# A change to a kernel

A Trainium2 kernel in raw Bass. Each change is traced through the code before it is run; then its result is given, and at the end why.

## The inputs

From the reference program:

~~~python
D_MODEL = 1024
BATCH = 1
SEQ = 256
DEPTH = 2
DEC_BATCH = 8
DEC_SEQ = 16
PAST_LEN = 256
CHUNK = 64
N_META = 16
HEAD_DIM = 64
N_HEADS_A = D_MODEL // (2 * HEAD_DIM)
N_HEADS_B = D_MODEL // (2 * HEAD_DIM)
N_KV_B = 2
GROUP_B = N_HEADS_B // N_KV_B
WINDOW = 128
WINDOW_CHUNKS = WINDOW // CHUNK
Q_BLOCK = 128
D_FF = 2816
N_EXPERTS = 8
TOP_K = 2
MOE_FF = 1408
EPS = 1e-6
NEG = -1e30
WIDTH_A = N_HEADS_A * HEAD_DIM
WIDTH_B = N_HEADS_B * HEAD_DIM
KV_WIDTH_B = N_KV_B * HEAD_DIM
OFF_QA = 0
OFF_KA = OFF_QA + WIDTH_A
OFF_VA = OFF_KA + WIDTH_A
OFF_FA = OFF_VA + WIDTH_A
OFF_QB = OFF_FA + N_HEADS_A
OFF_KB = OFF_QB + WIDTH_B
OFF_VB = OFF_KB + KV_WIDTH_B
IN_COLS = OFF_VB + KV_WIDTH_B
N_DENSE = (DEPTH + 1) // 2
N_MOE = DEPTH // 2
kernel_name = 'hybrid_fox_swa_stream_step'
_drawn_inputs = setup_inputs
def setup_inputs(seed: int = 0) -> dict:
    key = jax.random.key(seed)
    ks = jax.random.split(key, 28)
    f32 = jnp.float32
    def nrm(k, shape, scale=1.0):
        return jax.random.normal(k, shape, f32) * scale
    swa_rows = min(WINDOW, PAST_LEN)
    return {
        'x_prompt': nrm(ks[0], (BATCH, SEQ, D_MODEL)),
        'x_sample': nrm(ks[1], (DEC_BATCH, DEC_SEQ, D_MODEL)),
        'cache_fox_k': nrm(ks[2], (DEPTH, DEC_BATCH, PAST_LEN, N_HEADS_A, HEAD_DIM)),
        'cache_fox_v': nrm(ks[3], (DEPTH, DEC_BATCH, PAST_LEN, N_HEADS_A, HEAD_DIM)),
        'cache_fox_logf': jax.nn.log_sigmoid(2.0 + nrm(ks[4], (DEPTH, DEC_BATCH, PAST_LEN, N_HEADS_A))),
        'cache_swa_k': nrm(ks[5], (DEPTH, DEC_BATCH, swa_rows, N_KV_B, HEAD_DIM)),
        'cache_swa_v': nrm(ks[6], (DEPTH, DEC_BATCH, swa_rows, N_KV_B, HEAD_DIM)),
        'meta_tokens': nrm(ks[7], (N_META, D_MODEL)),
        'g_attn': 1.0 + nrm(ks[8], (DEPTH, D_MODEL), 0.05),
        'w_in': nrm(ks[9], (DEPTH, D_MODEL, IN_COLS), D_MODEL ** -0.5),
        'b_f': 2.0 + nrm(ks[10], (DEPTH, N_HEADS_A), 0.1),
        'qn_a': 1.0 + nrm(ks[11], (DEPTH, HEAD_DIM), 0.05),
        'kn_a': 1.0 + nrm(ks[12], (DEPTH, HEAD_DIM), 0.05),
        'qn_b': 1.0 + nrm(ks[13], (DEPTH, HEAD_DIM), 0.05),
        'kn_b': 1.0 + nrm(ks[14], (DEPTH, HEAD_DIM), 0.05),
        'sinks': nrm(ks[15], (DEPTH, N_HEADS_B)),
        'w_out': nrm(ks[16], (DEPTH, D_MODEL, D_MODEL), D_MODEL ** -0.5),
        'g_ffn': 1.0 + nrm(ks[17], (DEPTH, D_MODEL), 0.05),
        'w_gate': nrm(ks[18], (N_DENSE, D_MODEL, D_FF), D_MODEL ** -0.5),
        'w_up': nrm(ks[19], (N_DENSE, D_MODEL, D_FF), D_MODEL ** -0.5),
        'w_down': nrm(ks[20], (N_DENSE, D_FF, D_MODEL), D_FF ** -0.5),
        'w_router': nrm(ks[21], (N_MOE, D_MODEL, N_EXPERTS), D_MODEL ** -0.5),
        'b_router': nrm(ks[22], (N_MOE, N_EXPERTS), 0.01),
        'we_gate': nrm(ks[23], (N_MOE, N_EXPERTS, D_MODEL, MOE_FF), D_MODEL ** -0.5),
        'we_up': nrm(ks[24], (N_MOE, N_EXPERTS, D_MODEL, MOE_FF), D_MODEL ** -0.5),
        'we_down': nrm(ks[25], (N_MOE, N_EXPERTS, MOE_FF, D_MODEL), MOE_FF ** -0.5),
    }
def setup_inputs(seed=0):
    import zlib
    import numpy as np
    out = dict(_drawn_inputs(seed))
    spreads = {}
    factors = {'sinks': 2.748}
    for name, (base, spread) in spreads.items():
        noise = np.random.default_rng([zlib.crc32(name.encode()), seed]).standard_normal(out[name].shape)
        drawn = base * np.exp(spread * noise) if base else spread * noise
        out[name] = jnp.asarray(drawn.astype(out[name].dtype))
    for name, factor in factors.items():
        out[name] = (out[name] * factor).astype(out[name].dtype)
    return out
~~~

## The kernel

This version passes the check below. Parts that the changes do not touch are left out, as marked.

~~~python
from contextlib import ExitStack
import numpy as np
import concourse.bass as bass
from concourse import mybir
ALU = mybir.AluOpType
ACT = mybir.ActivationFunctionType
F32 = mybir.dt.float32
F32R = mybir.dt.float32r
U32 = mybir.dt.uint32
I32 = mybir.dt.int32
AX_X = mybir.AxisListType.X
P = 128
DEPTH = 2
D = 1024
KD = D // P
HD = 64
# ... lines 17 to 20 left out
T = TP + TSM
PAST = 256
CHUNK = 64
H = 8
# ... lines 25 to 43 left out
NT = TM // P
# ... lines 45 to 114 left out
NTAB_ATT = TO["tris"][0]
NTAB_NORM = TO["cumtri"][0]
def unit_plan():
    units = []
    for l in range(DEPTH):
        for pr in range(NPAIR):
            for kind in ("swa", "fox"):
                for s in range(2):
                    units.append(dict(l=l, kind=kind, pr=pr, what="sample", h2=0, s=s, rows=128,
                                      keys=384 if kind == "fox" else 256, d0=DS + 256 * s))
                units[-1]["last_sample"] = True
                if l < DEPTH - 1:
                    units.append(dict(l=l, kind=kind, pr=pr, what="meta", h2=0, q0=0, k0=0, rows=64, keys=NMETA, d0=DM,
                                      tiles=[(0, 0, NMETA)]))
                for h2 in range(2):
                    units.append(dict(l=l, kind=kind, pr=pr, what="prompt", h2=h2, q0=16, k0=0, rows=128, keys=144, d0=DA,
                                      tiles=[(1, 16, P), (0, 0, NMETA)]))
                for h2 in range(2):
                    if kind == "fox":
                        units.append(dict(l=l, kind=kind, pr=pr, what="prompt", h2=h2, q0=144, k0=0, rows=128, keys=TP,
                                          tiles=[(1, 16, P), (2, 144, P), (0, 0, NMETA)]))
                    else:
# ... lines 137 to 145 stand in the diff
UNITS = unit_plan()
BY_LAYER = [[u for u in UNITS if u["l"] == l] for l in range(DEPTH)]
def unit_groups(units):
    groups = []
    for u in units:
        mate = groups and len(groups[-1]) == 1 and u["what"] != "meta" and groups[-1][0]["what"] == u["what"] \
            and groups[-1][0].get("q0") == u.get("q0") and groups[-1][0]["g"] == u["g"]
        if mate:
            groups[-1].append(u)
        else:
            groups.append([u])
    return groups
GROUPS = [unit_groups(x) for x in BY_LAYER]
NG = 2 * NPAIR
NCOL = NPAIR * 3 + 1
COLS = [8, 9, 0, 4, 10, 1, 5, 11, 2, 6, 12, 3, 7]
XNF = 4
CBODY = 6
LOOP0, LOOP1 = CBODY, 3 * CBODY
OUTS_PER_LAYER = 17
SQ_PER_LAYER = 2 * KD + NCOL
LAG = 4
# ... lines 168 to 188 left out
def build(nc, xT, params, w_vf, w_col, w_o, w_gu, w_d, w_egu, w_ed0, w_ed1, w_r, ck_fox, cv_fox, clf,
          ck_swa, cv_swa, tables, o_kfox, o_vfox, o_lf, o_kswa, o_vswa, o_y):
    with ExitStack() as ctx:
# ... lines 192 to 195 left out
        bank = [ctx.enter_context(nc.psum_tensor(f"bank{i}", [P, 512], F32)) for i in range(8)]
# ... lines 197 to 204 left out
        def place(name, o, shape, dt=F32):
            n = int(np.prod(shape[1:]))
            assert o + n <= AREA, (name, o + n)
# ... lines 208 to 214 left out
        assert (MRAW - RAW) * PIECE <= 2 * KD * T
# ... lines 216 to 230 left out
        small = sb("small", [P, 32])
# ... lines 232 to 235 left out
        aT, _ = place("aT", 0, [P, KD, T])
        (qk, qbd, v_tok, vb_tok, NFp, NFs, clf_sb, lbd, kc, vc, ksw, vsw, nf_pmt, osm) = ([None] * DEPTH for _ in range(14))
        for l in range(DEPTH):
# ... lines 239 to 252 left out
            osm[l], _o = place(f"osm{l}", _o, [P, 256])
# ... lines 254 to 263 left out
        ctk, _ = place("ctk", _o, [P, NT, D])
# ... lines 265 to 268 left out
        yo, _ = place("yo", _o, [P, NT, D])
# ... lines 270 to 330 left out
        exp_ready, den_ready, recipd_ready, norm_ready = (sem(x) for x in (
            "exp_ready", "den_ready", "recipd_ready", "norm_ready"))
        probT_done, probT_copied, av_done, y_copied = (sem(x) for x in (
            "probT_done", "probT_copied", "av_done", "y_copied"))
        h_added = sem("h_added")
        nf_stored, nfs_loaded, nfp_loaded = (sem(x) for x in ("nf_stored", "nfs_loaded", "nfp_loaded"))
        osm_copied, osT_done, sH_ready, s_copied = (sem(x) for x in ("osm_copied", "osT_done", "sH_ready", "s_copied"))
        silu_ready, hid_ready = sem("silu_ready"), sem("hid_ready")
        h_added2 = sem("h_added2")
        ctT_done, ctk_stored = sem("ctT_done"), sem("ctk_stored")
        logits_done, memv_ready, pos_done, route = sem("logits_done"), sem("memv_ready"), sem("pos_done"), sem("route")
        cnt_ready = sem("cnt_ready")
        oneh_ready, oneh_used, sidx_ready = sem("oneh_ready"), sem("oneh_used"), sem("sidx_ready")
        iota_ready, empty_ready = sem("iota_ready"), sem("empty_ready")
        gidx_ready, didx_ready, xg_loaded, xgT_done = (sem(x) for x in ("gidx_ready", "didx_ready", "xg_loaded", "xgT_done"))
        msilu_ready, mh_ready, mhT_done = sem("msilu_ready"), sem("mh_ready"), sem("mhT_done")
        my_copied, my_stored = ([sem(f"{x}{hf}") for hf in range(2)] for x in ("my_copied", "my_stored"))
        y12_loaded = [[sem(f"y12_loaded{hf}{x}") for x in range(NT)] for hf in range(2)]
        hT_done, y_half, y_ready, y_out = (sem(x) for x in ("hT_done", "y_half", "y_ready", "y_out"))
        SB = [6, 2, 5, 4]
        def probT_of(n):
            return probT[:, n % 4, :] if n % 4 < 3 else sq[:, 0, 0:384]
        block = ctx.enter_context(nc.Block())
        last_of_g = {u["g"]: u["n"] for u in UNITS if u.get("last")}
        last_sample_of_g = {u["g"]: u["n"] for u in UNITS if u.get("last_sample")}
        def pair_tile(g):
# ... lines 357 to 362 stand in the diff
                return par[0:u["rows"], PC["sink"] + x:PC["sink"] + x + 1]
            return t[0:u["rows"], x:x + 1]
        def nsink_col(u):
            return sink_col(u, nsink)
        groups = [[0, 1], [2, 3, 4], [5, 6, 7], [8, 9, 10]]
        def count(c, it, per):
            return c if it is None else it * per + c
        def landing(p):
            m = p - AT["moe"]
            if m >= 0 and m % MRAW >= RAW:
                return raw_more[:, m % MRAW - RAW, 0:WIDTH[p]]
            return raw[:, (AT["moe"] + m % MRAW if m >= 0 else p) % RAW, 0:WIDTH[p]]
        def split_high(p, it=None, per=0):
            w, m = WIDTH[p], p - AT["moe"]
            if m >= 0:
                nc.scalar.wait_ge(moe_full[m % MRAW], count(16 * (m // MRAW + 1), it, 16 * (per // MRAW)))
            else:
                nc.scalar.wait_ge(raw_full[p % RAW], count(16 * (p // RAW + 1), it, 16 * (per // RAW)))
            if p >= SPL:
                nc.scalar.wait_ge(piece_done, count(p - SPL + 1, it, per))
            nc.scalar.activation(WH[:, p % SPL, 0:w], landing(p), ACT.Copy).then_inc(hi_ready, 1)
        def split_low(p, it=None, per=0):
# ... lines 385 to 392 left out
        def _(sp):
# ... lines 394 to 401 left out
            for l in range(DEPTH):
# ... lines 403 to 431 left out
                for pr in range(NPAIR):
                    prev = last_sample_of_g[max(l * NG + 2 * pr - 1, 0)]
# ... lines 434 to 459 left out
            def load_moe(src, m, it=None):
# ... lines 461 to 463 left out
                elif m >= RAW:
# ... lines 465 to 501 left out
        def _(pool):
# ... lines 503 to 511 left out
            for l in range(DEPTH):
# ... lines 513 to 533 left out
                def finish(x):
                    c = COLS[x]
                    pool.wait_ge(col_done, l * NCOL + x + 1)
                    if c < 4 or c > 8:
                        dst = qbd[l][:, c if c < 4 else c - 5, :].rearrange("p (b h q) -> p b h q", b=BS, h=2)
                        for h2 in range(2):
                            last = nc.gpsimd.tensor_copy(
                                dst[64 * h2:64 * h2 + 64, :, h2, :],
                                qk[l][64 * h2:64 * h2 + 64, c, TP:T].rearrange("p (b q) -> p b q", b=BS))
                        last.then_inc(qbd_ready, 1)
                    elif c < 8:
                        pool.dma_start(o_kfox[l, c - 4], qk[l][:, c, :]).then_inc(out_done, 16)
                    else:
                        pool.dma_start(o_kswa[l], qk[l][:, c, :]).then_inc(out_done, 16)
                add_eps(0)
                add_eps(1)
                for x, c in enumerate(COLS):
                    if x + 2 < NCOL:
                        if x and (COLS[x - 1] < 4 or COLS[x - 1] > 8):
                            pool.wait_ge(qbd_ready, 8 * l + sum(y < 4 or y > 8 for y in COLS[:x]))
                        add_eps(x + 2)
                    pool.wait_ge(sqe_ready, l * NCOL + min(x + 3, NCOL))
                    if x < NCOL - 2:
                        finish(x)
                pool.wait_ge(sqe_ready, (l + 1) * NCOL)
# ... lines 559 to 572 stand in the diff
                pool.wait_ge(didx_ready, n + 1)
                pool.sem_inc(pool_passed, 1)
                for hf in range(2):
                    pool.wait_ge(my_copied[hf], n + 1)
                    pool.sem_inc(pool_passed, 1)
                    nc.gpsimd.indirect_dma_start(
                        out=y_rows[hf][:, :], out_offset=bass.IndirectOffsetOnAxis(ap=didx[:, 0:1], axis=0),
                        in_=yev[:, 512 * hf:512 * hf + 512], in_offset=None, bounds_check=2 * TM, oob_is_err=False
                        ).then_inc(my_stored[hf], 16)
                for hf in range(2):
                    pool.wait_ge(my_stored[hf], n * 16 + 16)
                    pool.sem_inc(pool_passed, 1)
            def gather(e, n):
                if not isinstance(e, int):
                    pool.wait_ge(xgT_done, n * 2)
                    pool.sem_inc(pool_passed, 1)
                nc.gpsimd.tensor_copy(gidx[:, 0:1], slot_tok[:, bass.ds(e, 1)]).then_inc(gidx_ready, 1)
                pool.wait_ge(gidx_ready, n + 1)
                pool.sem_inc(pool_passed, 1)
                nc.gpsimd.indirect_dma_start(
                    out=xg[:, :], out_offset=None, in_=c_rows[:, :],
                    in_offset=bass.IndirectOffsetOnAxis(ap=gidx[:, 0:1], axis=0)).then_inc(xg_loaded, 16)
# ... lines 595 to 614 left out
        def _(pe):
# ... lines 616 to 642 left out
            def may_score(u):
                n, l, pr = u["n"], u["l"], u["pr"]
                fox = u["kind"] == "fox"
                qc, kk = (pr, 4 + pr) if fox else (9 + pr, 8)
                at = max(COLS.index(qc), COLS.index(kk))
                pe.wait_ge(col_done, l * NCOL + at + 1)
                if n >= 4:
                    pe.wait_ge(exp_ready, n - 3)
                if u["what"] == "sample":
                    if fox:
# ... lines 653 to 656 left out
            def scores(u):
                n, l, pr, rows, keys = u["n"], u["l"], u["pr"], u["rows"], u["keys"]
                S = bank[SB[n % 4]]
                fox = u["kind"] == "fox"
                qc, kk = (pr, 4 + pr) if fox else (9 + pr, 8)
                if u["what"] == "prompt":
                    h0, q0, k0 = 64 * u["h2"], u["q0"], u["k0"]
                    last = mm(S[0:rows, 0:keys], qk[l][h0:h0 + 64, qc, q0:q0 + rows], qk[l][h0:h0 + 64, kk, k0:k0 + keys],
                              start=True, stop=True)
                elif u["what"] == "meta":
                    for h2 in range(2):
                        h0 = 64 * h2
                        last = mm(S[32 * h2:32 * h2 + 32, 0:keys], qk[l][h0:h0 + 64, qc, 0:32], qk[l][h0:h0 + 64, kk, 0:keys],
                                  start=True, stop=True)
                else:
                    s = u["s"]
                    past = PAST if fox else 128
                    d = pr if fox else 4 + pr
                    mm(S[:, past:past + P], qbd[l][:, d, 128 * s:128 * s + 128], qk[l][:, kk, TP:T], start=True, stop=True)
                    for b4 in range(4):
                        b = 4 * s + b4
                        keysT = kc[l][:, 256 * b:256 * b + 256] if fox else ksw[l][:, 128 * b:128 * b + 128]
                        last = mm(S[32 * b4:32 * b4 + 32, 0:past], qbd[l][:, d, 32 * b:32 * b + 32], keysT,
                                  start=True, stop=True, tile_position=(0, 32 * b4))
# ... lines 681 to 687 stand in the diff
                tiles = u["tiles"] if u["what"] != "sample" else [(None, c, P) for c in range(0, keys, P)]
                for i, (_, c, w) in enumerate(tiles):
                    last = nc.tensor.transpose(PT[0:w, P * i:P * i + rows], prob[0:rows, n % 4, c:c + w],
                                               ident[0:rows, 0:rows])
                last.then_inc(probT_done, 1)
            def may_weigh(u):
                n = u["n"]
                pe.wait_ge(probT_copied, n + 1)
                if u["g"] and u["g"] != UNITS[n - 1]["g"]:
                    pe.wait_ge(s_copied, u["g"])
                if u["g"] and UNITS[n - 1].get("last_sample"):
                    pe.wait_ge(y_copied, u["g"])
            def av_prompt(group):
                tiles = group[0]["tiles"]
                for i, (t, _, w) in enumerate(tiles):
                    for u in group:
                        h0, q0 = 64 * u["h2"], u["q0"]
                        values = v_tok[u["l"]] if u["kind"] == "fox" else vb_tok[u["l"]]
                        c0 = 128 * u["pr"] if u["kind"] == "fox" else 0
                        last = mm(bank[0][h0:h0 + 64, q0:q0 + P], values[0:w, t, c0 + h0:c0 + h0 + 64],
                                  probT_of(u["n"])[0:w, P * i:P * i + P], start=(i == 0), stop=(i == len(tiles) - 1))
                        if i == len(tiles) - 1:
                            last.then_inc(av_done, 1)
            def av_meta(u):
                values = v_tok[u["l"]] if u["kind"] == "fox" else vb_tok[u["l"]]
                c0 = 128 * u["pr"] if u["kind"] == "fox" else 0
# ... lines 714 to 718 left out
            def av_sample(u):
                l, pr, s = u["l"], u["pr"], u["s"]
                fox = u["kind"] == "fox"
                pT = probT_of(u["n"])
                values = v_tok[l] if fox else vb_tok[l]
                c0 = 128 * pr if fox else 0
                nk = 3 if fox else 2
                if fox:
# ... lines 727 to 729 left out
                for i in range(nk - 1):
                    for b4 in range(4):
                        b = 4 * s + b4
                        vals = vc[l][:, (2 * b + i) * 128:(2 * b + i) * 128 + 128] if fox else vsw[l][:, 128 * b:128 * b + 128]
# ... lines 734 to 737 left out
            def samples_T(g):
                pe.wait_ge(osm_copied, g + 1)
                for s in range(2):
                    last = nc.tensor.transpose(bank[1][:, 256 + 128 * s:256 + 128 * s + 128], osm[l][:, 128 * s:128 * s + 128], ident)
                last.then_inc(osT_done, 1)
            for l in range(DEPTH):
                for i in range(4):
# ... lines 745 to 752 left out
                    for x, (t0, r) in enumerate(QT):
# ... lines 754 to 760 left out
                        if i == 3 and x == 0:
                            pe.wait_ge(sq_used, l * SQ_PER_LAYER + KD)
                            for y, (s0, _) in enumerate(QT):
# ... lines 764 to 779 left out
                def head_mean(x):
# ... lines 781 to 784 left out
                    elif x == 0:
# ... lines 786 to 803 left out
                groups_l = GROUPS[l]
                NU, u0 = len(BY_LAYER[l]), BY_LAYER[l][0]["n"]
                waiting = []
                for j in range(len(groups_l) + 3):
                    new = groups_l[j] if j < len(groups_l) else []
# ... lines 809 to 811 left out
                    elif j == 1:
                        pe.wait_ge(colroot_ready, (l + 1) * NCOL)
                    elif j == 2:
                        pe.wait_ge(col_done, (l + 1) * NCOL - 1)
                    elif j == 4:
                        pe.wait_ge(col_done, (l + 1) * NCOL)
                    for u in new:
                        may_score(u)
                    for u in new:
# ... lines 821 to 823 left out
                    if 0 <= j - 2 < len(groups_l):
                        for u in groups_l[j - 2]:
                            transposes(u)
                    if j >= 3:
                        old = groups_l[j - 3]
                        for u in old:
                            may_weigh(u)
                        if old[0]["what"] == "prompt":
                            av_prompt(old)
                        elif old[0]["what"] == "meta":
# ... lines 834 to 838 left out
                    reach = new[-1]["n"] if new else u0 + NU + 2 * (j - len(groups_l)) + 1
                    if waiting and reach >= waiting[0]["n"] + LAG + 4:
                        samples_T(waiting.pop(0)["g"])
                assert not waiting
# ... lines 843 to 887 left out
            def rows_of(i):
                t0, r = TT[i]
                for hf in range(2):
                    if i == 1:
                        pe.wait_ge(h_added, DEPTH * KD - 1 + hf)
                    elif i == 2:
# ... lines 894 to 991 left out
        def _(act):
            A = nc.scalar.activation
            def square(i, src):
                if i >= 2:
                    act.wait_ge(sq_used, i - 1)
                A(sq[:, i % 2, :], src, ACT.Square).then_inc(sq_ready, 1)
            def norm_square(l, w, k):
                if w:
                    act.wait_ge(h_added, l * KD + k + 1)
                elif l:
                    act.wait_ge(h_added2, (l - 1) * KD + k + 1)
                square(l * SQ_PER_LAYER + (KD + NCOL) * w + k, hT[:, k, :])
            def part_high(i, k):
                g0 = PC["g_ffn" if i % 2 else "g_attn"]
                A(aH[(i + 1) // 2][:, k, :], hT[:, k, :], ACT.Copy, scale=par[:, g0 + k:g0 + k + 1]).then_inc(aH_ready, 1)
# ... lines 1007 to 1014 left out
            for l in range(DEPTH):
# ... lines 1016 to 1019 left out
                A(rtc[:, :, :].rearrange("p t e -> p (t e)"), bank[0][:, 400:400 + 4 * E], ACT.Sqrt, bias=eps_col[:, 0:1]
# ... lines 1021 to 1023 left out
                for i, (t0, r) in enumerate(QT):
                    A(v_tok[l][0:r, i, 0:VHALF], bank[i][0:r, 0:VHALF], ACT.Copy, scale=rsc[0:r, i, 0:1]).then_inc(va_copied, 1)
                split_high(v + 3 + SPL)
                act.wait_ge(za_ready, l + 1)
                A(le[:, :, :], le[:, :, :], ACT.Exp, scale=-1.0).then_inc(ze_ready, 1)
                act.wait_ge(ze_ready, l + 1)
                A(le[:, :, :], le[:, :, :], ACT.Ln, bias=1.0).then_inc(zl_ready, 1)
                def head_root(x):
# ... lines 1032 to 1034 left out
                    A(rt[:, x % 2, :], bank[4 + x % 2][:, 0:T], ACT.Sqrt).then_inc(colroot_ready, 1)
# ... lines 1036 to 1043 left out
                head_root(NCOL - 1)
                def exps(u):
                    n, rows, keys = u["n"], u["rows"], u["keys"]
                    nm = small[0:rows, 4 + n % 4:5 + n % 4]
                    act.wait_ge(negmax_ready, n + 1)
                    if n >= 4:
                        act.wait_ge(probT_done, n - 3)
                    if u["kind"] == "swa":
                        A(small[0:rows, 16 + n % 4:17 + n % 4], sink_col(u), ACT.Exp, bias=nm)
                    A(prob[0:rows, n % 4, 0:keys], bank[SB[n % 4]][0:rows, 0:keys], ACT.Exp, bias=nm, scale=-1.0,
                      accum_out=small[0:rows, 8 + n % 4:9 + n % 4]).then_inc(exp_ready, 1)
                def copy_T(u):
                    n, rows, keys = u["n"], u["rows"], u["keys"]
                    act.wait_ge(probT_done, n + 1)
                    if n >= 4:
                        act.wait_ge(av_done, n - 3)
                    PT = bank[3 if n % 2 else 7]
                    if keys < P:
                        last = A(probT_of(n)[0:keys, 0:rows], PT[0:keys, 0:rows], ACT.Copy)
                    else:
                        w = -(-keys // P) * P
                        last = A(probT_of(n)[:, 0:w], PT[:, 0:w], ACT.Copy)
# ... lines 1066 to 1072 stand in the diff
                    for h2 in range(2):
                        last = A(aH[l][64 * h2:64 * h2 + 64, pair_tile(g), TP:T].rearrange("p (b q) -> p b q", b=BS),
                                 smp[64 * h2:64 * h2 + 64, :, h2, :], ACT.Copy)
                    last.then_inc(sH_ready, 1)
                def take_prompt(g):
# ... lines 1078 to 1094 stand in the diff
                    if AT["wo", l] + m + SPL < len(WIDTH):
                        split_high(AT["wo", l] + m + SPL)
                    norm_square(l, 1, m)
                    if l < DEPTH - 1:
                        part_high(2 * l + 1, m)
                if l % 2 == 0:
                    act.wait_ge(mean_done, 3)
                    A(rt[:, 0, :], bank[6][:, 0:T], ACT.Sqrt, bias=eps_col[:, 0:1]).then_inc(root_ready, 1)
                    def chunk(c, it=None):
                        p = AT["gu"] + 2 * c
                        split_high(p + SPL, it, 2 * CBODY)
                        act.wait_ge(gs_ready, count(c + 1, it, CBODY))
                        A(sq[:, c % 2, :], sq[:, c % 2, :], ACT.Silu).then_inc(silu_ready, 1)
                        split_high(p + 1 + SPL, it, 2 * CBODY)
                    for c in range(LOOP0):
                        chunk(c)
                    with act.Fori(0, (LOOP1 - LOOP0) // CBODY) as i:
                        for c in range(LOOP0, LOOP0 + CBODY):
                            chunk(c, i)
                    for c in range(LOOP1, FCH):
                        chunk(c)
                    for m in range(KD):
# ... lines 1117 to 1124 left out
            A(rtc[:, 0:NT, :].rearrange("p t e -> p (t e)"), bank[2][:, 0:NT * E], ACT.Sqrt, bias=eps_col[:, 0:1]).then_inc(root_ready, 1)
            act.wait_ge(recip_ready, 2 * DEPTH)
            for i in range(NT):
                for hf in range(2):
                    act.wait_ge(ctT_done, 2 * i + hf + 1)
                    A(ctk[:, i, 512 * hf:512 * hf + 512], bank[RB[i][hf]][:, :], ACT.Copy, scale=rsc[:, i, 0:1]).then_inc(ctk_copied, 1)
            act.wait_ge(pe_in, 1)
            A(gate[:, :, :], tmp8[:, :, :], ACT.Exp).then_inc(pe_exp, 1)
            def copy_tokens(n, hf, b=7):
                act.wait_ge(xgT_done, n * 2 + (hf + 1))
                A(xTH[:, 4 * hf:4 * hf + 4, :].rearrange("p k t -> p (k t)"), bank[b][:, :], ACT.Copy).then_inc(xTH_ready, 1)
# ... lines 1136 to 1139 left out
            with act.Fori(0, MAXR) as r:
                with act.If(most > r * P):
                    with act.Fori(0, E) as e:
                        n = r * E + e
                        M = AT["moe"] + SPL
                        def copy_hidden(j):
                            act.wait_ge(mhT_done, n * 4 + (j + 1))
                            c0, w = groups[j][0], len(groups[j])
                            A(mTH[:, c0:c0 + w, :].rearrange("p c t -> p (c t)"), bank[0 if j == 3 else 4][:, 0:P * w],
                              ACT.Copy).then_inc(mTH_ready, 1)
                        for j in range(MBLK):
# ... lines 1151 to 1155 left out
                            A(sg[:, j % 2, :], bank[2 * (j % 2)][:, 0:MB], ACT.Silu).then_inc(msilu_ready, 1)
# ... lines 1157 to 1172 left out
                        A(yev[:, 0:512], bank[5][:, :], ACT.Copy).then_inc(my_copied[0], 1)
# ... lines 1174 to 1187 left out
        def _(dve):
# ... lines 1189 to 1192 left out
            def part_low(i, k):
                g0 = PC["g_ffn" if i % 2 else "g_attn"]
                dve.wait_ge(aH_ready, i * KD + k + 1)
                V.scalar_tensor_tensor(aL[(i + 1) // 2][:, k, :], hT[:, k, :], par[:, g0 + k:g0 + k + 1],
                                       aH[(i + 1) // 2][:, k, :].bitcast(F32), ALU.mult, ALU.subtract).then_inc(aL_ready, 1)
# ... lines 1198 to 1203 left out
            for l in range(DEPTH):
                if l == 0:
                    dve.wait_ge(tab_loaded, 16)
                V.tensor_scalar(gq[:, 0:1], par[:, PC["qn_a"]:PC["qn_a"] + 1], -HD ** -0.5, None, ALU.mult)
                V.tensor_scalar(gq[:, 1:1 + NPAIR], qscale, par[:, PC["qn_b"]:PC["qn_b"] + 1], None, ALU.mult)
                V.tensor_scalar(nsink[:, :], par[:, PC["sink"]:PC["sink"] + 16], -1.0, None, ALU.mult).then_inc(gains_ready, 1)
# ... lines 1210 to 1216 left out
                V.reciprocal(rsc[:, :, :], rtc[:, :, :]).then_inc(recip_ready, 1)
# ... lines 1218 to 1220 left out
                for i, (t0, r) in enumerate(QT):
                    rest = H * HD - VHALF
                    by = rsc[0:r, i, 0:1]
                    V.scalar_tensor_tensor(lz[0:r, i, :], bank[4 + i][0:r, rest + P:VHALF], by, bf[0:r, :], ALU.mult, ALU.add)
                    V.tensor_scalar(v_tok[l][0:r, i, VHALF:], bank[4 + i][0:r, 0:rest], by, None, ALU.mult)
                    V.tensor_scalar(vb_tok[l][0:r, i, :], bank[4 + i][0:r, rest:rest + P], by, None, ALU.mult).then_inc(vb_copied, 1)
                split_low(v + 3 + SPL)
                dve.wait_ge(vb_copied, 4 * (l + 1))
                V.scalar_tensor_tensor(le[:, :, :], lz[:, :, :], -1.0, lz[:, :, :], ALU.mult, ALU.max).then_inc(za_ready, 1)
# ... lines 1230 to 1232 left out
                V.tensor_tensor(lbd[l][:, :].rearrange("p (j b h) -> p j b h", j=NPAIR, b=BS),
                                bmask.rearrange("p (j b h) -> p j b h", j=NPAIR, b=BS),
                                lf[:, 3, :].rearrange("p (j h) -> p j h", j=NPAIR).unsqueeze(2).to_broadcast([P, NPAIR, BS, 2]),
                                ALU.mult).then_inc(lbd_ready, 1)
                def column(x):
                    if x + 2 < NCOL:
                        split_low(AT["col", l] + x + 1 + SPL)
                    if x < 0:
                        dve.wait_ge(mean_done, 2 if l == 0 else 5)
                        V.tensor_scalar(eps_ms, bank[6][:, 0:T], EPS, EPS * EPS, ALU.mult, ALU.add).then_inc(em_ready, 1)
# ... lines 1243 to 1246 left out
                    V.reciprocal(rs[:, x % 2, :], rt[:, x % 2, :]).then_inc(colrecip_ready, 1)
# ... lines 1248 to 1250 left out
                    V.scalar_tensor_tensor(qk[l][:, c, :], bank[x % 4][:, 0:T], g, rs[:, x % 2, :],
                                           ALU.mult, ALU.mult).then_inc(col_done, 1)
# ... lines 1253 to 1261 left out
                def negmax_of(u, r0=0, r1=None):
                    n = u["n"]
                    return small[r0:u["rows"] if r1 is None else r1, 4 + n % 4:5 + n % 4]
                def add_mask(u):
# ... lines 1266 to 1269 left out
                    m = dict(prompt=cmask, meta=mmask[0:rows, :], sample=smask[:, u.get("s", 0), :])[u["what"]]
                    V.tensor_tensor(S[0:rows, keys - w:keys], S[0:rows, keys - w:keys], m, ALU.add).then_inc(masked, 1)
                def add_and_max(u):
                    n, rows, keys = u["n"], u["rows"], u["keys"]
                    S = bank[SB[n % 4]]
                    if u["kind"] == "swa":
                        dve.wait_ge(scores_ready, n + 1)
                        x = 2 if u["what"] == "meta" else 3 if u["what"] == "sample" else u["h2"]
# ... lines 1278 to 1283 left out
                    if u["what"] == "sample":
                        dve.wait_ge(nfs_loaded, 32 * (u["l"] * NPAIR + u["pr"] + 1))
                        nf = [(0, rows, smp[:, u["s"], :])]
                    else:
                        dve.wait_ge(nfp_loaded, 16 * (u["l"] * NPAIR + u["pr"] + 1))
                        if u["what"] == "meta":
                            nf = [(0, 32, pmt[0:32, 0:keys]), (32, 64, pmt[32:64, TP:TP + keys])]
                        else:
                            nf = [(0, rows, pmt[0:rows, u["h2"] * TP:u["h2"] * TP + keys])]
                    dve.wait_ge(masked, u["ki"] + 1)
                    for r0, r1, t in nf:
                        last = V.tensor_tensor_reduce(S[r0:r1, 0:keys], S[r0:r1, 0:keys], t, 1.0, 3e38, ALU.add, ALU.min,
                                                      negmax_of(u, r0, r1))
                    last.then_inc(negmax_ready, 1)
                def add_sink(u):
                    n, rows = u["n"], u["rows"]
                    dve.wait_ge(exp_ready, n + 1)
                    V.tensor_tensor(small[0:rows, 20 + n % 4:21 + n % 4], small[0:rows, 8 + n % 4:9 + n % 4],
                                    small[0:rows, 16 + n % 4:17 + n % 4], ALU.add).then_inc(den_ready, 1)
                def reciprocal(u):
                    n, rows = u["n"], u["rows"]
                    x = 8 if u["kind"] == "fox" else 20
                    if u["kind"] == "fox":
# ... lines 1307 to 1313 stand in the diff
                    smp = bank[1][:, 256:512].rearrange("p (b h q) -> p b h q", b=BS, h=2)
                    for h2 in range(2):
                        hs = slice(64 * h2, 64 * h2 + 64)
                        last = V.tensor_tensor(aL[l][hs, pair_tile(g), TP:T].rearrange("p (b q) -> p b q", b=BS), smp[hs, :, h2, :],
                                               aH[l][hs, pair_tile(g), TP:T].bitcast(F32).rearrange("p (b q) -> p b q", b=BS),
                                               ALU.subtract)
                    last.then_inc(s_copied, 1)
                def take_prompt(g):
                    dve.wait_ge(yH_ready, g + 1)
                    t0 = 0 if l < DEPTH - 1 else NMETA
                    V.tensor_tensor(aL[l][:, pair_tile(g), t0:TP], bank[0][:, t0:TP], aH[l][:, pair_tile(g), t0:TP].bitcast(F32),
                                    ALU.subtract).then_inc(y_copied, 1)
                units = BY_LAYER[l]
                NU, u0 = len(units), units[0]["n"]
                for i in range(NU + LAG + 3):
                    new, old = (units[i] if i < NU else None), (units[i - 2] if 2 <= i < NU + 2 else None)
                    if i == 2:
                        column(NCOL - 2)
                    elif i == LAG + 1:
                        column(NCOL - 1)
                    elif i == LAG + 2:
                        split_low(AT["col", l] + NCOL - 1 + SPL)
                    if new and new["kind"] == "fox":
                        add_mask(new)
                    if old and old["kind"] == "swa":
                        add_sink(old)
                    if old and old["kind"] == "fox":
                        reciprocal(old)
                    if new:
# ... lines 1343 to 1349 stand in the diff
                    dve.wait_ge(out_done, 16 * DEPTH * OUTS_PER_LAYER)
                for m in range(KD):
                    p = AT["wo", l] + m
                    dve.wait_ge(piece_done, p + 1)
                    t0 = 0 if l < DEPTH - 1 else NMETA
                    V.tensor_tensor(hT[:, m, t0:T], hT[:, m, t0:T], bank[m % 2][:, t0:T], ALU.add).then_inc(h_added, 1)
                    if l == DEPTH - 1:
                        dve.wait_ge(h_added, l * KD + m + 1)
                        V.tensor_scalar(aT[:, m, t0:T], hT[:, m, t0:T], par[:, PC["g_ffn"] + m:PC["g_ffn"] + m + 1], None,
                                        ALU.mult).then_inc(a_ready, 1)
                    if p + SPL < len(WIDTH):
                        split_low(p + SPL)
                    if l < DEPTH - 1 and m:
                        part_low(2 * l + 1, m - 1)
                if l % 2 == 0:
                    part_low(2 * l + 1, KD - 1)
                    dve.wait_ge(out_done, 16 * OUTS_PER_LAYER * (l + 1))
                    dve.wait_ge(root_ready, 2 * l + 2)
                    V.reciprocal(rs[:, 0, :], rt[:, 0, :]).then_inc(recip_ready, 1)
                    dve.wait_ge(recip_ready, 2 * l + 2)
                    def chunk(c, it=None):
                        p = AT["gu"] + 2 * c
                        split_low(p + SPL, it, 2 * CBODY)
                        dve.wait_ge(piece_done, count(p + 1, it, 2 * CBODY))
                        V.tensor_tensor(sq[:, c % 2, :], bank[2 * (c % 2)][:, 0:T], rs[:, 0, :], ALU.mult).then_inc(gs_ready, 1)
                        dve.wait_ge(piece_done, count(p + 2, it, 2 * CBODY))
                        up = rt[:, c % 2, :]
                        V.tensor_tensor(up, bank[2 * (c % 2) + 1][:, 0:T], rs[:, 0, :], ALU.mult).then_inc(us_ready, 1)
# ... lines 1378 to 1385 left out
                        V.tensor_tensor(high, sq[:, c % 2, :], up, ALU.mult).then_inc(hH_ready, 1)
                        V.tensor_tensor(up, sq[:, c % 2, :], up, ALU.mult).then_inc(htmp_ready, 1)
# ... lines 1388 to 1417 left out
            V.reciprocal(rsc[:, 0:NT, :], rtc[:, 0:NT, :]).then_inc(recip_ready, 1)
            dve.wait_ge(recip_ready, 2 * DEPTH)
            dve.wait_ge(logits_done, 1)
            for i in range(NT):
                V.scalar_tensor_tensor(lg[:, i, :], bank[3 + i][:, 0:E], rsc[:, i, 0:1], br, ALU.mult, ALU.add).then_inc(route, 1)
# ... lines 1423 to 1430 left out
            step(V.tensor_tensor(cmp2[:, :, :], cmp2[:, :, :], first.unsqueeze(1).to_broadcast([P, NT, 64]), ALU.mult))
# ... lines 1432 to 1435 left out
            step(V.tensor_scalar(posm[:, :, :], mem[:, :, :], -1e6, 1e6, ALU.mult, ALU.add))
# ... lines 1437 to 1446 left out
            def find_slots(n, nth, after_first=None):
# ... lines 1448 to 1467 left out
                V.tensor_scalar(empty[:, 0:1], bank[5][:, 1:2], 0.5, float(OOB), ALU.is_lt, ALU.mult)
                V.tensor_scalar(empty[:, 1:E], found[:, :, 1], 0.5, float(OOB), ALU.is_lt, ALU.mult).then_inc(empty_ready, 1)
# ... lines 1470 to 1479 left out
            step(V.tensor_tensor(gate[:, :, :], gate[:, :, :], mem[:, :, :], ALU.mult))
            step(V.tensor_reduce(rden[:, 0:NT], gate[:, :, :], AX_X, ALU.add))
            step(V.reciprocal(rden[:, 4:4 + NT], rden[:, 0:NT]))
            step(V.tensor_tensor(gate[:, :, :], gate[:, :, :], rden[:, 4:4 + NT].unsqueeze(2).to_broadcast([P, NT, E]), ALU.mult))
            for w, sel in enumerate((sel1, sel2)):
                step(V.tensor_tensor(tmp8[:, :, :], gate[:, :, :], sel[:, :, :], ALU.mult))
# ... lines 1486 to 1495 left out
            with dve.Fori(0, MAXR) as r:
                with dve.If(most > r * P):
                    with dve.Fori(0, E) as e:
# ... lines 1499 to 1506 left out
                        for j in range(MBLK):
# ... lines 1508 to 1511 left out
                            V.tensor_tensor(mh[:, MB * j:MB * j + MB], sg[:, j % 2, :], bank[2 * (j % 2) + 1][:, 0:MB],
                                            ALU.mult).then_inc(mh_ready, 1)
# ... lines 1514 to 1540 left out
            for hf in range(2):
                for x in range(NT):
# ... lines 1543 to 1545 left out
                    V.scalar_tensor_tensor(out, y[:, x, 0:512], gcol[:, x:x + 1], bank[YB[x][hf]][:, :],
                                           ALU.mult, ALU.add).then_inc(y_half, 1)
                    dve.wait_ge(y_half, NT * hf + x + 1)
                    V.scalar_tensor_tensor(out, y[:, x, 512:1024], gcol[:, NT + x:NT + x + 1], out,
                                           ALU.mult, ALU.add).then_inc(y_ready, 1)
def kernel(**inputs):
    import concourse.bacc as bacc
    from concourse.bass_utils import run_bass_kernel_spmd
    x = {k: np.asarray(v) for k, v in inputs.items()}
# ... lines 1555 to 1557 left out
    A = H * HD
# ... lines 1559 to 1562 left out
    for l in range(DEPTH):
        w = x["w_in"][l]
        q_a, k_a, v_a, f_a, q_b, k_b, v_b = np.split(w, [A, 2 * A, 3 * A, 3 * A + H, 4 * A + H, 4 * A + H + P], axis=1)
# ... lines 1566 to 1571 left out
        rows = np.concatenate([np.arange(A)] + [A + pc for pc in pair_cols])
# ... lines 1573 to 1604 left out
    for name, a in arrays.items():
        arrays[name] = c(a)
        args[name] = nc.dram_tensor(name, a.shape, mybir.dt.from_np(a.dtype), kind="ExternalInput").ap()
    outs = {"o_kfox": (DEPTH, NPAIR, P, T), "o_vfox": (DEPTH, T, A), "o_lf": (DEPTH, T, H), "o_kswa": (DEPTH, P, T),
            "o_vswa": (DEPTH, T, P), "o_y": (TM, D)}
    for name, shape in outs.items():
# ... lines 1611 to 1622 left out
    def sample(a):
        return c(a[:, TP:].reshape((DEPTH, BS, TSEQ) + a.shape[2:]))
    return (c(y[:SEQ][None]), c(y[SEQ:].reshape(BS, TSEQ, D)), prompt(kf), prompt(vf_o), prompt(lf),
            c(ks[:, None, TP - W:TP]), c(vs[:, None, TP - W:TP]), sample(kf), sample(vf_o), sample(lf),
            sample(ks), sample(vs))
~~~

## The check

Each version is built for the chip and then run in the instruction-level simulator with its race detector on. The run must end, and the outputs must be finite and agree with the reference within bounds. A version can fail by a data race, a semaphore race, a deadlock, NaN or inf, wrong values, a read of memory that it has not written, or a refusal by the build. The simulator fills memory that was never written with NaN and refuses most reads of bytes that still belong to an earlier tile. The race detector takes semaphore waits and drains, with what follows from them, as order. Queue order serves between TensorE's matmuls and transposes, except in the row-tile case below; on another engine it does not order a compute instruction's write after an earlier compute instruction's read, whatever the distance. It also counts as data races, when nothing orders them, two engines on one PSUM bank and 32-partition quadrant, reads included; two matmuls from different row tiles of one tiling mode into one bank and quadrant; and two Pool instructions in which different Q7 cores both read or both write the same 16 partitions, the cores being counted from each operand's start partition. A wait on an engine's compute instruction covers its earlier compute instructions. Most reads of SBUF or PSUM bytes last written under another tensor's name are refused, padding included.

## Change 1, to the kernel above

~~~diff
--- before.py
+++ after.py
@@ -137,9 +137,11 @@
                         units.append(dict(l=l, kind=kind, pr=pr, what="prompt", h2=h2, q0=144, k0=16, rows=128, keys=256,
                                           d0=DB, tiles=[(1, 0, P), (2, P, P)]))
                 units[-1]["last"] = True
-    g, of_kind = 0, dict(swa=0, fox=0)
+    g, of_kind, ni = 0, dict(swa=0, fox=0), 0
     for n, u in enumerate(units):
         u["n"], u["g"], u["ki"] = n, g, of_kind[u["kind"]]
+        u["ni"] = ni
+        ni += u["what"] != "sample"
         of_kind[u["kind"]] += 1
         g += u.get("last", False)
     return units
@@ -357,6 +359,9 @@
             return g % NG // 2 + (0 if g % 2 else NPAIR)
         after_sample = {u["n"]: u["g"] for u in UNITS if u.get("last_sample")}
         after_last = {u["n"]: u["g"] for u in UNITS if u.get("last")}
+        def recip_col(u):
+            x = 24 + 2 * (u["g"] % 4) + u["s"] if u["what"] == "sample" else 12 + u["n"] % 4
+            return small[0:u["rows"], x:x + 1]
         def sink_col(u, t=None):
             x = 4 * u["pr"] + (2 if u["what"] == "meta" else 3 if u["what"] == "sample" else u["h2"])
             if t is None:
@@ -559,14 +564,16 @@
                 pool.wait_ge(qbd_ready, 8 * l + sum(y < 4 or y > 8 for y in COLS[:-2]))
                 for j, u in enumerate(BY_LAYER[l]):
                     if j == 6:
-                        pool.wait_ge(norm_ready, u["n"])
+                        pool.wait_ge(norm_ready, u["ni"])
                         finish(NCOL - 2)
                         finish(NCOL - 1)
                         pool.wait_ge(qbd_ready, 8 * (l + 1))
                     n, rows, keys = u["n"], u["rows"], u["keys"]
+                    if u["what"] == "sample":
+                        continue
                     pool.wait_ge(recipd_ready, n + 1)
                     nc.gpsimd.tensor_scalar(prob[0:rows, n % 4, 0:keys], prob[0:rows, n % 4, 0:keys],
-                                            small[0:rows, 12 + n % 4:13 + n % 4], None, ALU.mult).then_inc(norm_ready, 1)
+                                            recip_col(u), None, ALU.mult).then_inc(norm_ready, 1)
                 sum_squares(l, 1)
             def store_rows(e, n):
                 nc.gpsimd.tensor_copy(didx[:, 0:1], slot_tok[:, bass.ds(e + E, 1)]).then_inc(didx_ready, 1)
@@ -681,7 +688,10 @@
                 last.then_inc(scores_ready, 1)
             def transposes(u):
                 n, rows, keys = u["n"], u["rows"], u["keys"]
-                pe.wait_ge(norm_ready, n + 1)
+                if u["what"] == "sample":
+                    pe.wait_ge(exp_ready, n + 1)
+                else:
+                    pe.wait_ge(norm_ready, u["ni"] + 1)
                 if n >= 2:
                     pe.wait_ge(probT_copied, n - 1)
                 PT = bank[3 if n % 2 else 7]
@@ -1066,7 +1076,12 @@
                     last.then_inc(probT_copied, 1)
                 def copy_samples(g):
                     act.wait_ge(av_done, last_sample_of_g[g] + 1)
-                    A(osm[l][:, :], bank[1][:, 0:256], ACT.Copy).then_inc(osm_copied, 1)
+                    act.wait_ge(recipd_ready, last_sample_of_g[g] + 1)
+                    for u in BY_LAYER[l]:
+                        if u["g"] == g and u["what"] == "sample":
+                            c = slice(128 * u["s"], 128 * u["s"] + 128)
+                            last = A(osm[l][:, c], bank[1][:, c], ACT.Copy, scale=recip_col(u))
+                    last.then_inc(osm_copied, 1)
                 def take_samples(g):
                     act.wait_ge(osT_done, g + 1)
                     smp = bank[1][:, 256:512].rearrange("p (b h q) -> p b h q", b=BS, h=2)
@@ -1078,17 +1093,28 @@
                     act.wait_ge(av_done, last_of_g[g] + 1)
                     t0 = 0 if l < DEPTH - 1 else NMETA
                     A(aH[l][:, pair_tile(g), t0:TP], bank[0][:, t0:TP], ACT.Copy).then_inc(yH_ready, 1)
-                units = BY_LAYER[l]
-                NU, u0 = len(units), units[0]["n"]
-                for i in range(NU + LAG + 3):
-                    if LAG <= i < NU + LAG:
-                        copy_T(units[i - LAG])
-                    if i < NU:
-                        exps(units[i])
-                    for ago, of, do in ((LAG + 2, after_sample, copy_samples), (LAG + 5, after_sample, take_samples),
-                                        (LAG + 2, after_last, take_prompt)):
-                        if i >= ago and u0 + i - ago in of:
-                            do(of[u0 + i - ago])
+                groups_l = GROUPS[l]
+                NU, u0 = len(BY_LAYER[l]), BY_LAYER[l][0]["n"]
+                due = sorted([(n + LAG + 2, 0, g) for n, g in after_sample.items() if u0 <= n < u0 + NU]
+                             + [(n + LAG + 5, 1, g) for n, g in after_sample.items() if u0 <= n < u0 + NU]
+                             + [(n + LAG + 2, 2, g) for n, g in after_last.items() if u0 <= n < u0 + NU])
+                for j in range(len(groups_l) + 3):
+                    new = groups_l[j] if j < len(groups_l) else []
+                    if 0 <= j - 2 < len(groups_l):
+                        for u in groups_l[j - 2]:
+                            copy_T(u)
+                    for u in new:
+                        exps(u)
+                    reach = new[-1]["n"] if new else u0 + NU + 2 * (j - len(groups_l)) + 1
+                    while due and due[0][0] <= reach:
+                        _, what, g = due.pop(0)
+                        if what == 0:
+                            copy_samples(g)
+                        elif what == 1:
+                            take_samples(g)
+                        else:
+                            take_prompt(g)
+                assert not due
                 if l == DEPTH - 1:
                     A(rtc[:, 0, 0:1], eps_col[:, 0:1], ACT.Sqrt)
                 for m in range(KD):
@@ -1307,7 +1333,7 @@
                         dve.wait_ge(exp_ready, n + 1)
                     else:
                         dve.wait_ge(den_ready, u["ki"] + 1)
-                    V.reciprocal(small[0:rows, 12 + n % 4:13 + n % 4], small[0:rows, x + n % 4:x + n % 4 + 1]
+                    V.reciprocal(recip_col(u), small[0:rows, x + n % 4:x + n % 4 + 1]
                                  ).then_inc(recipd_ready, 1)
                 def take_samples(g):
                     dve.wait_ge(sH_ready, g + 1)
@@ -1343,7 +1369,7 @@
                         add_and_max(new)
                     if old and old["kind"] == "swa":
                         reciprocal(old)
-                    for ago, of, do in ((LAG + 6, after_sample, take_samples), (LAG + 2, after_last, take_prompt)):
+                    for ago, of, do in ((LAG + 7, after_sample, take_samples), (LAG + 3, after_last, take_prompt)):
                         if i >= ago and u0 + i - ago in of:
                             do(of[u0 + i - ago])
                 if l == DEPTH - 1:
~~~

### Trace

1. Hunks in order.
 - `unit_plan`: adds `ni`, the count of earlier non-sample units.
 - `recip_col`: samples take `small` column 24+2*(g%4)+s, others keep 12+n%4.
 - Pool: the j==6 wait uses `ni`; samples skip the normalising multiply.
 - PE `transposes`: samples wait `exp_ready`, others `norm_ready` at ni+1.
 - ACT `copy_samples`: adds a `recipd_ready` wait and two scaled copies of bank 1 columns 0:256 into `osm`.
 - ACT loop: per group instead of per unit, with a `due` list.
 - DVE: `reciprocal` writes `recip_col`; the two takes move to LAG+7 and LAG+3.

2. Indices. Layer 0 has 7 units per g (s,s,meta,p,p,p,p): 56 units in 32 groups of sizes 2,1,2,2. Layer 1 has 6 per g: 48 units in 24 groups of 2. Layer 0 `ni` over n=0..7 is 0,0,0,1,2,3,4,5. Unit 2 is Pool's first, so `norm_ready` reaches 1 and PE waits ni+1=1. At layer 0 j==6, ni=4 and units 2 to 5 have incremented. At layer 1 j==6 the unit is n=62, a sample; the wait block stands before `continue`, so it runs. `ni` carries on across layers, as the semaphore does. Counts agree.

3. Is the scale applied to the right axis? Sample scores have rows (b4,h2,q) at 32*b4, and `samples_T` turns `osm` columns 128*s into bank 1 columns 256+128*s, later viewed as "(b h q)". So `osm` rows are query rows and its column half is s. A [128,1] scale per row for half s is the row reciprocal of that unit. Division after the weighting is the same algebra. Unnormalised values are at most 1 and masked ones are 0. The matmul lines of `av_sample` are left out, but the layout follows from what `samples_T` does. ScalarE takes a [128,1] scale with a PSUM source; legal.

4. Who writes columns 24..31 before the read? `V.reciprocal(recip_col(u), ...)` for both s. ACT waits `recipd_ready` at last_sample+1, which covers s=0 too. The tensor is [P,32], and the highest column is 24+6+1=31. Printed users end at column 23; left-out lines could hold others, which is not guessed. Reuse comes at g+4: DVE waits `exp_ready` of a unit at least 24 later, an ACT instruction issued after `copy_samples(g)`, so the read is covered.

5. Samples drop the chain recipd -> norm -> transpose -> `probT_done`. Which WAR orders went with it? `exps(n)` writes columns 8+n%4 and 16+n%4, read by DVE for n-4. ACT also waits `negmax_ready` n+1, incremented at DVE trip i=n, while the reads for n-4 were at trip n-2; covered. DVE column 20+n%4, read by `reciprocal(n-4)` and written by `add_sink(n)`: `add_sink` waits `exp_ready` n+1, which follows `negmax_ready` n+1, which covers the earlier DVE read. Column 12+n%4, if n-4 is non-sample: `probT_done` n-3 still follows norm. If n-4 is a sample, the last Pool reader is n-8 or older, transposed earlier in PE order. Closed.

6. `prob` slot n%4: `exps(n)` waits `probT_done` n-3. For samples PE is now the only reader and Pool does not touch the slot. PE reads after `exp_ready`, the writer's own increment.

7. Slot 3 of probT is `sq[:, 0, 0:384]`. Is it written too early in layer 1? Index 3 lies in group 1, so `copy_T` comes at ACT j=3, after exps of indices 0..5; formerly it followed index 6. Column squares are read by PE for the means, and `head_root(NCOL-1)` on ACT consumes the last mean before this loop. Index 5 also waits a negmax issued after `column(NCOL-1)` at i=5. No overlap.
 Banks 7 and 3 for early transposes: PE at j==2 waits `col_done` for 12 columns; column 11 is the last user of bank 3. Good.

8. Deadlock, ACT against PE. PE step j scores group j, transposes j-2, weighs j-3. ACT step j copies j-2, then exps j. Scoring n needs exp of n-4, in group j-2 at the latest, with the meta singleton included (n+1 needs n-3, in group j-2). Transposing j-2 needs copies of units two back, ACT step j-1. `copy_T` needs av of n-4, in group j-4 or older, PE step j-1. No cycle.

9. Deadlock with the takes. Let n be the last sample, J its group.
 - Layer 0 groups after J: n+1; n+2,3; n+4,5; n+6,7; n+8; n+9,10; n+11,12. ACT copies samples at J+4 (reach n+7), PE weighed J at J+3. `samples_T` follows at n+8, J+5. ACT takes at J+6 after exps up to n+10. DVE takes at i=n+11, having already issued negmax n+11. PE's next sample av is at J+7, after the scores of n+11. Good.
 - Layer 1: n+1,2; n+3,4; n+5,6; n+7,8; n+9,10. Copy at J+3, with PE's av of J at J+3. Take at J+5 needs negmax n+10; DVE stops at n+11. The next sample group's av is at J+6, whose scores include n+11. Good.
 - Prompt, last unit m: ACT due at m+6. In layer 0 that step is exps m+6,m+7, needing negmax m+7, which DVE issues before `take_prompt` at i=m+7. This closes only because the DVE offset became LAG+3. PE needs `y_copied` at step 5 groups after, later than the scores of m+7.

10. Tails. Final ACT reaches are NU+1, NU+3, NU+5; the last prompt is due at NU-1+6=NU+5 and the last layer 1 take at NU-5+9=NU+4, so `assert not due` holds. DVE's last trip is i=NU+6: NU-1+7=NU+6 and NU-5+11=NU+6. Both run.

11. Bank 1 and `osm`. ACT's two copies finish before `osm_copied` (the increment on the last covers the first), so `samples_T` writes afterwards. Next av of samples waits `s_copied`, so DVE reads of columns 256:512 never meet ACT's next copy. `osm` is rewritten after `take_samples(g-1)` waited `osT_done`: due at n_prev+9 against n_prev+12 or later. Bank 0: DVE reads after `yH_ready`, PE rewrites after `y_copied`.

12. Weighing: no certain or possible fault was found. The riskiest new access is ACT's read of columns 24..31 and their reuse, closed by the `recipd_ready` wait and by `exp_ready` of group g+4; the tightest scheduling point is the layer 0 prompt take, closed by LAG+3. Left-out users of `norm_ready` or of those columns remain unseen. The forecast is that the version passes.

Verdict before the run: it passes the check (chance of passing: 87 in 100).

### Result

The version passed the check. It also gave the right result on a Trainium2 chip.

## Why change 1 passed

A near version deadlocked:

~~~text
DeadlockException: Deadlock detected!
simulate(): machine quiescent with 20 timeline(s) still parked — deadlock:
  core 0 I-1062: parked on SemWait { wait: SyncWait { sync_type: semaphore, id: 179, ant_name: Some("recipd_ready"), wait_mode: sem_ge_imm, wait_value: Some(12), wait_reg: None }, receive_overhead_ns: 35 }
  core 0 I-173: parked on SemWait { wait: SyncWait { sync_type: semaphore, id: 176, ant_name: Some("negmax_ready"), wait_mode: sem_ge_imm, wait_value: Some(14), wait_reg: None }, receive_overhead_ns: 0 }
[cut]
~~~

From that version to this one:

~~~diff
--- before.py
+++ after.py
@@ -1370,5 +1370,5 @@
                     if old and old["kind"] == "swa":
                         reciprocal(old)
-                    for ago, of, do in ((LAG + 6, after_sample, take_samples), (LAG + 2, after_last, take_prompt)):
+                    for ago, of, do in ((LAG + 7, after_sample, take_samples), (LAG + 3, after_last, take_prompt)):
                         if i >= ago and u0 + i - ago in of:
                             do(of[u0 + i - ago])
~~~

The place that could most easily break is the hand-over of `take_prompt` between ScalarE and VectorE in layer 0. There the units fall into groups 0,1 | 2 | 3,4 | 5,6 | 7,8 | 9 | 10,11 | 12,13.

The first prompt unit marked `last` is n=6. ScalarE's entry is due at 6+LAG+2=12. It is popped only after the whole group 12,13, so `yH_ready` comes after `exps` of unit 13, which waits for `negmax_ready` 14.

In the near version VectorE enters `take_prompt` at i=12, with `(LAG + 2, after_last, take_prompt)`. It has then issued `negmax_ready` 13 and, through `reciprocal` of unit 10, `recipd_ready` 11. It waits for `yH_ready` 1 while ScalarE waits for 14.

The message shows exactly the waits `negmax_ready` 14 and `recipd_ready` 12, the latter likely Pool's for unit 11. VectorE's own wait is in the cut part, so `yH_ready` is likely, from the code.

With `LAG + 3` VectorE runs trip 13 first, issues `negmax_ready` 14 and then waits. The rule comes from the code: an in-order queue must issue what its partner needs before it waits on that partner.

For samples, ScalarE's take follows `exps` of at most n+10, which VectorE has served by trip n+10. By this count `LAG + 6` alone would not close the cycle; not run separately.

The trace in hindsight. Step 9 decided it: it found that ScalarE's prompt take follows `exps` of m+6 and m+7, and that the order closes "only because the DVE offset became LAG+3". With m=6 this gives units 12 and 13 and `negmax_ready` 14, as in the near version's message. Step 3 rested on the left-out matmul lines of `av_sample`, step 4 on unprinted users of `small` columns 24 to 31, and step 7 on left-out column-mean lines. The passing check and the right result on the chip show no harm from these in the runs made.

To carry over. When one engine's loop goes from single units to groups and its partner's stays per unit, compute for each hand-over the last semaphore value the grouped side needs before it signals. Then check that the partner issues that value before its own wait, in particular where a singleton group shifts the pairing.
